# A change to a kernel

A Trainium2 kernel in raw Bass. Each change is traced through the code before it is run; then its result is given, and at the end why.

## The inputs

From the reference program:

~~~python
D_MODEL = 1024
BATCH = 1
SEQ = 256
DEPTH = 1
ATTN_HEADS = 8
HEAD_DIM = 64
ATTN_WIDTH = ATTN_HEADS * HEAD_DIM
IDX_HEADS = 8
IDX_DIM = 32
MAX_TOPK_KEYS = 256
Q_BLOCK = 64
SSD_HEADS = 8
SSD_HEAD_DIM = 64
SSD_WIDTH = SSD_HEADS * SSD_HEAD_DIM
SSD_GROUPS = 2
D_STATE = 128
CONV_WIDTH = 4
CHUNK = 128
MIX_WIDTH = ATTN_WIDTH + SSD_WIDTH
PEER_HEADS = 8
N_KEYS = 128
N_EXPERTS = N_KEYS * N_KEYS
PEER_QUERY_DIM = 256
PEER_HALF = PEER_QUERY_DIM // 2
PEER_SUB_TOPK = 16
PEER_TOPK = 16
TOK_BLOCK = 128
ROPE_THETA = 10000.0
LN_EPS = 1e-5
DEEPNORM_ALPHA = (2 * DEPTH) ** 0.25
DEEPNORM_BETA = (8 * DEPTH) ** -0.25
IN_SIZES = (ATTN_WIDTH, ATTN_WIDTH, ATTN_WIDTH, IDX_HEADS * IDX_DIM, IDX_DIM, IDX_HEADS,
            SSD_WIDTH, SSD_WIDTH + 2 * SSD_GROUPS * D_STATE, SSD_HEADS)
IN_WIDTH = sum(IN_SIZES)
SPLIT_POINTS = tuple(sum(IN_SIZES[:i + 1]) for i in range(len(IN_SIZES) - 1))
XBC_WIDTH = SSD_WIDTH + 2 * SSD_GROUPS * D_STATE
~~~

The reference program's inputs, by name, type and shape:

~~~text
x: float32 [1, 256, 1024]
positions: int32 [1, 256]
w_in: float32 [1, 1024, 3376]
conv_w: float32 [1, 4, 1024]
conv_b: float32 [1, 1024]
dt_bias: float32 [1, 8]
a_log: float32 [1, 8]
d_skip: float32 [1, 8]
ssm_norm_w: float32 [1, 512]
w_out: float32 [1, 1024, 1024]
ln1_g: float32 [1, 1024]
ln1_b: float32 [1, 1024]
peer_wq: float32 [1, 1024, 2048]
peer_k1: float32 [1, 128, 128]
peer_k2: float32 [1, 128, 128]
peer_u: float32 [1, 16384, 1024]
peer_v: float32 [1, 16384, 1024]
ln2_g: float32 [1, 1024]
ln2_b: float32 [1, 1024]
~~~

## The kernel

This version passes the check below. Parts that the changes do not touch are left out, as marked.

~~~python
from contextlib import ExitStack
import concourse.bass as bass
import numpy as np
from concourse import mybir
P = 128
D_MODEL, SEQ = 1024, 256
TILES = SEQ // P
KT = D_MODEL // P
HEADS, HEAD_DIM = 8, 64
ATTN_WIDTH = HEADS * HEAD_DIM
IDX_HEADS, IDX_DIM = 8, 32
TOPK_KEYS = min(256, SEQ // 4)
SSD_HEADS, SSD_WIDTH, GROUPS, CONV_WIDTH = 8, 512, 2, 4
GROUP_HEADS = SSD_HEADS // GROUPS
IDX_COLS = IDX_HEADS * IDX_DIM + IDX_DIM + IDX_HEADS
XBC_WIDTH = SSD_WIDTH + 2 * GROUPS * P
CT = XBC_WIDTH // P
Q0, K0, V0, I0 = 0, ATTN_WIDTH, 2 * ATTN_WIDTH, 3 * ATTN_WIDTH
Z0 = I0 + IDX_COLS
X0 = Z0 + SSD_WIDTH
DT0 = X0 + XBC_WIDTH
PEER_HEADS, N_KEYS, PEER_TOPK = 8, 128, 16
SIDES = 2 * PEER_HEADS
UNITS = TILES * PEER_HEADS
SLOTS = PEER_TOPK
ROPE_THETA, LN_EPS = 10000.0, 1e-5
ALPHA = 2.0 ** 0.25
TWO_PI = 2.0 * np.pi
TWO_PI_HI = 6.28125
TWO_PI_MID = float(np.float32(np.round((TWO_PI - TWO_PI_HI) * 2.0 ** 20) / 2.0 ** 20))
TWO_PI_LO = float(np.float32(TWO_PI - TWO_PI_HI - TWO_PI_MID))
ROUND_MAGIC = 1.5 * 2.0 ** 23
SIN_LIMIT = 3.1415925
NON_CAUSAL, TAKEN, TAKEN_BELOW, NOT_SELECTED = -3.0e38, -3.4e38, -3.2e38, -1.0e30
HALF_FREQS = HEAD_DIM // 2 + IDX_DIM // 2
PSUM_BANKS = 8
def psum_jobs():
    both = range(TILES)
    sums = [[("cum_col", t), ("cum_row", t, 0), ("cum_row", t, 1)] for t in both]
    idx_dots = [[("idx_dot", t, g) for g in range(4)] for t in both]
    logits = [[("logits", t, n) for n in range(4)] for t in both]
    probs = [[("T_p", t, n) for n in range(2 * (t + 1))] for t in both]
    outs = [[("out", t, half) for half in range(2)] for t in both]
    jobs = [("proj_idx", t) for t in both] + [("proj_q", t) for t in both] + [("T_idx", t) for t in both]
# ... lines 45 to 52 stand in the diff
    jobs += [("peer_q", 1, 3), ("key_scores", 1, 2), ("key_scores", 1, 3)]
    for h in range(4, PEER_HEADS):
        jobs += [("peer_q", 0, h), ("key_scores", 0, h), ("peer_q", 1, h), ("key_scores", 1, h)]
# ... lines 56 to 62 stand in the diff
            oldest = [b for b in oldest if b > 1]
        place[job] = oldest.pop(0)
        oldest.append(place[job])
        filled[place[job]] += 1
        uses[job] = filled[place[job]]
    return place, uses, filled
def first_slots():
    start = [10, 11, 12, 13, 14, 15, 1, 10, 11, 12, 13, 5, 14, 15, 0, 1]
    grow = [10, 11, 12, 13, 5, 14, 15, 0, 1, 10, 11, 2, 12, 8, 9, 13]
    ring = [6, 7, 5, 14, 15, 0, 1, 10, 11, 2, 12, 8, 9, 13]
    return start + grow + 2 * ring + ring[:4] + ring[4:] + ring[:4] + [4, 3]
def build_layer(nc, x, x_columns, positions, inv_freq, w_idx, w_in, conv_taps, dt_bias, a_log, d_skip, ssm_norm_w,
                w_out, ln1_g, ln1_b, peer_wq, peer_k1, peer_k2, expert_uv, ln2_g, ln2_b, out):
    f32, i32, u32 = mybir.dt.float32, mybir.dt.int32, mybir.dt.uint32
    ALU, ACT, AX = mybir.AluOpType, mybir.ActivationFunctionType, mybir.AxisListType
    job_bank, job_use, bank_uses = bank_plan()
    early = first_slots()
    EARLY_UNITS = len(early) // SLOTS
    LOOP_FIRST, LOOP_TURNS = PEER_HEADS + 1, 3
    assert LOOP_FIRST + 2 * LOOP_TURNS == UNITS - 1
    LN2_UNIT = 5
    LATE_QUERIES = {4 * 2 + 1 + n: (n % 2, 4 + n // 2) for n in range(2 * (PEER_HEADS - 4))}
    turn = early[-SLOTS:]
    assert len(early) == EARLY_UNITS * SLOTS and sorted(turn) == list(range(SLOTS))
    ctx = ExitStack()
    with ctx:
        def sb(name, words, dtype=f32):
            return ctx.enter_context(nc.sbuf_tensor(name, [P, words], dtype))
        def sem(name):
            return ctx.enter_context(nc.semaphore(name))
        CHUNK, SLOT = KT * 512, 2 * D_MODEL
        arena = sb("arena", SLOTS * SLOT)
        SCRATCH = 0
        def view(tensor, at, *dims):
            size = int(np.prod(dims))
            flat = tensor[:, at:at + size]
            if len(dims) == 2:
                return flat.rearrange("p (a b) -> p a b", a=dims[0])
            if len(dims) == 3:
                return flat.rearrange("p (a b c) -> p a b c", a=dims[0], b=dims[1])
            return flat
        def chunk(position, columns=512):
            return view(arena, position * CHUNK, KT, columns)
        logits = view(arena, SCRATCH, HEADS, SEQ)
        RAW_LEN = SEQ + CONV_WIDTH - 1
        xbc_raw = view(arena, SCRATCH + 2048, CT, RAW_LEN)
        rope_a = view(arena, SCRATCH + 2048, 512)
        rope_b = view(arena, SCRATCH + 2560, 512)
        at = SCRATCH + 2048 + CT * RAW_LEN
        decay = view(arena, at, SSD_HEADS, P)
        turns = view(arena, at, 2 * TILES * HALF_FREQS)
        idx_nat = view(arena, at + 640, TILES, 3 * P)
# ... lines 115 to 131 left out
        rel = [logits, view(mix, 0, HEADS, SEQ)]
# ... lines 133 to 256 left out
        query_order = [job[1:] for job in job_bank if job[0] == "peer_q"]
        score_order = [job[1:] for job in job_bank if job[0] == "key_scores"]
# ... lines 259 to 262 left out
        def queries_of(t, h):
            return peer_q_t[:, query_order.index((t, h)) % PEER_QS, :, :]
# ... lines 265 to 284 left out
        def exp_gate(act, u):
            act.wait_ge(best_ready, u + 1)
            nc.scalar.activation(gate_e[:, :], best[:, :], ACT.Exp, bias=neg_best[:, :],
                                 accum_out=gate_sum[:, :]).then_inc(gate_exp_ready, 1)
        @block.sync
        def _(sp):
# ... lines 291 to 315 left out
            wait_job(sp, ("logits", 1, 3))
# ... lines 317 to 321 left out
            for h in range(4, PEER_HEADS):
                wait_job(sp, ("peer_q", 1, h - 4))
# ... lines 324 to 334 left out
        def _(pool):
# ... lines 336 to 347 left out
            last_readers = {0: ("pv", 1), 2: ("T_y", 1), 3: ("peer_q", 1, 7), 4: ("peer_q", 1, 6), 5: ("proj_v", 1),
                            6: ("out", 1, 1), 7: ("out", 1, 1), 8: ("out", 1, 0), 9: ("out", 1, 0), 10: ("proj_xbc", 1, 0),
                            11: ("proj_xbc", 1, 0), 12: ("proj_xbc", 1, 1), 13: ("proj_xbc", 1, 1), 14: ("proj_z", 1), 15: ("proj_z", 1)}
            def gather_unit(u, parity, n=SLOTS):
# ... lines 352 to 355 left out
                for j, slot in enumerate(slots_of(u)[:n]):
                    if isinstance(u, int) and u == 0 and j == 8:
                        pool.wait_ge(experts_ready, 1)
                    if isinstance(u, int) and u < EARLY_UNITS:
# ... lines 360 to 362 left out
                        if slot in before:
                            pool.wait_ge(slot_used, len(before) - before[::-1].index(slot))
# ... lines 365 to 395 left out
        def _(pe):
# ... lines 397 to 402 left out
            def project(job, name, t, width=512, ks=range(KT)):
                if ks[0] == 0:
                    wait_bank(pe, job)
                for k in ks:
                    if name == "idx" and k % 2 == 0:
                        pe.wait_ge(idx_in[k // 2], 32)
                    last = mm(bank(job)[:, 0:width], lhsT=x_t[:, k, t * P:(t + 1) * P], rhs=weight_rows(name, k, width),
                              start=k == 0, stop=k == KT - 1)
                if ks[-1] == KT - 1:
                    last.then_inc(full(job), 1)
            def project_xbc(t, n, blocks=range(4)):
                job = ("proj_xbc", t, n)
                if blocks[0] == 0:
                    wait_bank(pe, job)
                for c in blocks:
                    for k in range(KT):
                        last = mm(bank(job)[:, c * P:(c + 1) * P], lhsT=weight_rows(f"xbc{n}", k)[:, c * P:(c + 1) * P],
                                  rhs=x_t[:, k, t * P:(t + 1) * P], start=k == 0, stop=k == KT - 1)
                if blocks[-1] == 3:
                    last.then_inc(full(job), 1)
            def transposed_qk(s, t):
                pe.wait_ge(qk_nat_ready[s], t + 1)
                transposes(("T_qk", s, t), [qk_nat[t][:, s, n * P:(n + 1) * P] for n in range(4)])
# ... lines 426 to 436 left out
            def running_sums(t):
                job = ("cum_col", t)
                wait_bank(pe, job)
                mm(bank(job)[:, 0:SSD_HEADS], lhsT=upper[:, :], rhs=dta[:, t * SSD_HEADS:(t + 1) * SSD_HEADS],
                   start=True, stop=True).then_inc(full(job), 1)
                for half in range(2):
                    job = ("cum_row", t, half)
                    wait_bank(pe, job)
                    for n in range(4):
                        col = t * SSD_HEADS + 4 * half + n
                        last = mm(bank(job)[:, n * P:(n + 1) * P], lhsT=dta[:, col:col + 1].broadcast_to([P, P]),
                                  rhs=upper[:, :], start=True, stop=True)
                    last.then_inc(full(job), 1)
            def logits_of(t, some=range(4)):
                pe.wait_ge(qk_t_ready, 2 * t + 2)
                nk = (t + 1) * P
                for n in some:
                    job = ("logits", t, n)
# ... lines 455 to 469 left out
            def transposed_probs(t):
                pe.wait_ge(probs_ready, t + 1)
                for n in range(2 * (t + 1)):
                    kb, half = n // 2, n % 2
                    transposes(("T_p", t, n), [logits[:, 4 * half + h, kb * P:(kb + 1) * P] for h in range(4)])
# ... lines 475 to 512 left out
            def transposed_h(t, half):
                pe.wait_ge(h_ready, 2 * t + half + 1)
                transposes(("T_h", t, half), [x_sb[:, t, k * P:(k + 1) * P] for k in range(4 * half, 4 * half + 4)])
            def queries(t, h):
                job = ("peer_q", t, h)
                pe.wait_ge(w_in_sem[f"wq{h}"], 16)
                for n in range(2):
                    job = ("first_q",) if (t, h, n) == (0, 0, 0) else ("peer_q", t, h)
# ... lines 521 to 529 left out
            def carry_state():
                job = ("state",)
# ... lines 532 to 538 left out
            def scores_of_keys(t, h):
                job = ("key_scores", t, h)
                if (t, h) == (0, 0):
                    job = ("first_scores",)
# ... lines 543 to 546 left out
                job, sides = ("key_scores", t, h), range((t, h) == (0, 0), 2)
                pe.wait_ge(peer_q_ready, query_order.index((t, h)) + 1)
# ... lines 549 to 584 left out
                            last.then_inc(half_back[half], 1)
                    if j < SLOTS - 1:
                        last.then_inc(slot_used, 1)
            def spread_ln2(part):
                job = ("ln2", part)
                pe.wait_ge(ln2_in, 2 * 16)
                wait_bank(pe, job)
                mm(bank(job)[:, :], lhsT=ident[0:4, part:part + 1].broadcast_to([4, P]), rhs=ln2_rows[0:4, :],
                   start=True, stop=True).then_inc(full(job), 1)
            def sum_group(u, g):
                sum_slots(u, u // PEER_HEADS, slot_groups(u)[g], first_unit=u % PEER_HEADS == 0)
            ATTN, SSD = range(0, 4), range(4, 8)
            pe.wait_ge(consts_ready, 4)
            for t in range(TILES):
                project(("proj_idx", t), "idx", t, IDX_COLS + SSD_HEADS)
            pe.wait_ge(w_in_sem["q"], 32)
            for t in range(TILES):
                project(("proj_q", t), "q", t)
            for t in range(TILES):
                pe.wait_ge(idx_nat_ready, t + 1)
                transposes(("T_idx", t), [idx_nat[:, t, n * P:(n + 1) * P] for n in range(3)])
            pe.wait_ge(keys_in, 3 * 16)
            pe.wait_ge(w_in_sem["k"], 16)
            project(("proj_k", 0), "k", 0)
            index_dots(0)
            project(("proj_k", 1), "k", 1)
            transposed_qk(0, 0)
            transposed_qk(1, 0)
            index_dots(1)
            pe.wait_ge(dta_ready, 1)
            running_sums(0)
            logits_of(0)
            for n in range(2):
                pe.wait_ge(w_in_sem[f"xbc{n}"], 16)
                project_xbc(0, n)
            transposed_probs(0)
            pe.wait_ge(w_in_sem["v"], 16)
            project(("proj_v", 0), "v", 0)
            pe.wait_ge(w_in_sem["z"], 16)
            project(("proj_z", 0), "z", 0, ks=range(0, 2))
            pe.wait_ge(silu_ready, 2)
            cb_and_xs(0)
            attend(0)
            project(("proj_z", 0), "z", 0, ks=range(2, 6))
            transposed_attention(0)
            y_diagonal(0)
            project(("proj_z", 0), "z", 0, ks=range(6, KT))
            project_out(0, 0, ATTN)
            transposed_y(0)
            project_out(0, 1, ATTN)
            for half in range(2):
                project_out(0, half, SSD)
# ... lines 637 to 653 stand in the diff
            queries(0, 1)
            scores_of_keys(0, 1)
            project(("proj_v", 1), "v", 1, ks=range(0, 4))
            sum_group(0, 1)
            project(("proj_v", 1), "v", 1, ks=range(4, KT))
            sum_group(0, 2)
            attend(1)
            pe.wait_ge(silu_ready, 4)
            cb_and_xs(1)
            job = ("y_off",)
            pe.wait_ge(state_ready, 1)
            wait_bank(pe, job)
            for g in range(GROUPS):
                last = mm(bank(job)[:, g * 256:(g + 1) * 256], lhsT=xbc[:, 6 + g, P:SEQ],
                          rhs=state_t[:, g * 256:(g + 1) * 256], start=True, stop=True)
            last.then_inc(full(job), 1)
            sum_group(0, 3)
            transposed_attention(1)
            y_diagonal(1)
            queries(0, 2)
            sum_group(0, 4)
            scores_of_keys(0, 2)
            project_out(1, 0, ATTN)
            sum_group(0, 5)
            project_out(1, 1, ATTN)
            transposed_y(1)
            sum_group(0, 6)
            project_out(1, 0, SSD)
            sum_group(0, 7)
            sum_group(1, 0)
            project_out(1, 1, SSD)
            sum_group(1, 1)
            sum_group(1, 2)
            queries(0, 3)
            sum_group(1, 3)
            scores_of_keys(0, 3)
            transposed_h(1, 0)
            transposed_h(1, 1)
            sum_group(1, 4)
            queries(1, 0)
            sum_group(1, 5)
            queries(1, 1)
            scores_of_keys(1, 0)
            sum_group(1, 6)
            queries(1, 2)
            scores_of_keys(1, 1)
            sum_group(1, 7)
            queries(1, 3)
            scores_of_keys(1, 2)
            for u in range(2, PEER_HEADS - 1):
                for g in range(4):
# ... lines 705 to 731 left out
        def _(act):
# ... lines 733 to 769 left out
            def take_qk(s, t):
                job, now = ("T_qk", s, t), slice(t * P, (t + 1) * P)
# ... lines 772 to 777 left out
            def take_xbc(t, n):
                job, now = ("proj_xbc", t, n), slice(t * P, (t + 1) * P)
# ... lines 780 to 791 left out
            def silu_z(t):
                job = ("proj_z", t)
# ... lines 794 to 803 left out
            def exp_decay(t):
                act.wait_ge(decay_arg_ready, t + 1)
                if t == 0:
                    run(to_end[:, :], to_end[:, :], ACT.Exp)
                else:
                    run(exp_cum[:, :], cum[:, SSD_HEADS:], ACT.Exp)
                run(decay, decay, ACT.Exp).then_inc(decay_ready, 1)
            def exp_logits(t):
                nk = (t + 1) * P
                act.wait_ge(logits_ready, t + 1)
                for h in range(HEADS):
                    last = run(logits[:, h, 0:nk], logits[:, h, 0:nk], ACT.Exp, bias=row_max[:, h:h + 1],
                               accum_out=row_sum[:, t * HEADS + h:t * HEADS + h + 1])
                last.then_inc(probs_ready, 1)
            def take_probs(t):
                wait_job(act, ("T_p", t, 2 * t + 1))
                for n in range(2 * (t + 1)):
                    job = ("T_p", t, n)
                    wait_job(act, job)
                    half = n % 2
                    run(probs_t[t][:, n // 2, 4 * half:4 * half + 4, :], bank_view(job, 4, P), ACT.Copy).then_inc(free(job), 1)
                    act.wait_ge(free(job), use(job))
                    act.sem_inc(probs_t_ready, 1)
# ... lines 827 to 838 left out
            def take_b():
                job = ("T_b",)
# ... lines 841 to 844 left out
            def take_state():
                job = ("state",)
# ... lines 847 to 850 left out
            def take_h(t):
                for half in range(2):
                    job = ("T_h", t, half)
# ... lines 854 to 857 left out
            def take_queries(t, h):
                job = ("peer_q", t, h)
                n = query_order.index((t, h))
                if n >= PEER_QS:
                    wait_job(act, ("key_scores", *query_order[n - PEER_QS]))
# ... lines 863 to 866 left out
            def take_scores(t, h):
                job = ("key_scores", t, h)
# ... lines 869 to 872 left out
            def weigh_slots(u, parity, g):
                last, group = isinstance(u, int) and u == UNITS - 1, slot_groups(u)[g]
                part = slice(group[0], group[-1] + 1)
                act.wait_ge(dots_ready, groups_done(u, g))
                run(gelu[:, parity, part], dots[:, parity, part], ACT.Gelu).then_inc(gelu_ready, 1)
                if g == 0:
                    act.wait_ge(gate_ready, u + 1)
                act.wait_ge(gelu_ready, groups_done(u, g))
                for j in group:
                    done = run(weight[:, parity, j:j + 1], gelu[:, parity, j:j + 1], ACT.Copy, scale=gate[:, parity, j:j + 1])
                done.then_inc(weight_ready, 1)
                act.wait_ge(weight_ready, groups_done(u, g))
                for j in group:
                    if last:
                        if j >= 8:
                            act.wait_ge(slot_used, u * SLOTS + j - 7)
                        run(diag[:, j % 8, :], ident[:, :], ACT.Copy, scale=weight[:, parity, j:j + 1]).then_inc(diag_ready, 1)
                    else:
                        at = slots_of(u)[j] * SLOT + D_MODEL
                        run(arena[:, at:at + D_MODEL], arena[:, at:at + D_MODEL], ACT.Copy,
                            scale=weight[:, parity, j:j + 1]).then_inc(scaled_ready, 1)
# ... lines 894 to 897 left out
                        ACT.Copy).then_inc(sum_copied[half], 1)
            def take_ln2(part):
                job = ("ln2", part)
                wait_job(act, job)
                act.wait_ge(ln1_done, 1)
                run(ln_rows[:, part * 512:(part + 1) * 512], bank(job)[:, :], ACT.Copy).then_inc(free(job), 1)
                act.wait_ge(free(job), use(job))
                act.sem_inc(ln2_ready, 1)
            def weigh_unit(u, parity):
                last = isinstance(u, int) and u == UNITS - 1
                if not last:
                    exp_gate(act, u + 1)
                for g in range(len(slot_groups(u))):
                    weigh_slots(u, parity, g)
                    if last and g == 1:
                        copy_sum(TILES - 1)
                    if isinstance(u, int) and u == PEER_HEADS and g == 0:
                        copy_sum(0)
                    if isinstance(u, int) and u == PEER_HEADS and g == 2:
                        root_of_variance(TILES)
            take_index_dots(0)
            take_qk(0, 0)
            take_qk(1, 0)
            take_index_dots(1)
            exp_decay(0)
            exp_logits(0)
            act.wait_ge(keys_in, 3 * 16)
            act.wait_ge(scratch_roped, 1)
            take_xbc(0, 0)
            silu_xbc(0, 0)
            take_xbc(0, 1)
            take_probs(0)
            silu_xbc(0, 1)
            take_v(0)
            take_mixed("T_attn", 0, attn_t_ready, 0)
            silu_z(0)
            root_of_squares(0)
            take_mixed("T_y", 4, y_t_ready, 0)
            take_qk(0, 1)
            take_qk(1, 1)
            take_b()
            root_of_variance(0)
            take_h(0)
            job = ("first_q",)
            wait_job(act, job)
            run(queries_of(0, 0)[:, 0, :], bank(job)[:, 0:P], ACT.Copy).then_inc(free(job), 1)
            act.wait_ge(free(job), use(job))
            act.sem_inc(first_side_taken, 1)
            job = ("peer_q", 0, 0)
            wait_job(act, job)
            run(queries_of(0, 0)[:, 1, :], bank(job)[:, P:2 * P], ACT.Copy).then_inc(free(job), 1)
# ... lines 949 to 962 stand in the diff
            take_queries(0, 1)
            take_scores(0, 1)
            weigh_slots(0, 0, 1)
            weigh_slots(0, 0, 2)
            take_v(1)
            exp_gate(act, 1)
            weigh_slots(0, 0, 3)
            take_mixed("T_attn", 0, attn_t_ready, 1)
            weigh_slots(0, 0, 4)
            take_queries(0, 2)
            root_of_squares(1)
            take_scores(0, 2)
# ... lines 975 to 984 stand in the diff
            take_queries(0, 3)
            weigh_slots(1, 1, 4)
            take_scores(0, 3)
            take_h(1)
            weigh_slots(1, 1, 5)
            take_queries(1, 0)
            weigh_slots(1, 1, 6)
            take_queries(1, 1)
            take_scores(1, 0)
            weigh_slots(1, 1, 7)
            take_queries(1, 2)
            take_scores(1, 1)
            for u in range(2, PEER_HEADS - 1):
                exp_gate(act, u + 1)
                for g in range(4):
                    weigh_slots(u, u % 2, g)
                    if (u, g) == (2, 0):
                        take_queries(1, 3)
                        take_scores(1, 2)
                    if (u, g) == (2, 1):
                        take_scores(1, 3)
                    if 4 * u + g - 1 in LATE_QUERIES:
                        take_scores(*LATE_QUERIES[4 * u + g - 1])
                    if 4 * u + g in LATE_QUERIES:
                        take_queries(*LATE_QUERIES[4 * u + g])
                    if u == LN2_UNIT:
                        take_ln2(g)
            act.wait_ge(decay_masked, TILES)
            run(alpha_ident[:, :], ident[:, :], ACT.Copy, scale=ALPHA).then_inc(alpha_ready, 1)
            for u in range(PEER_HEADS - 1, LOOP_FIRST):
                weigh_unit(u, u % 2)
            with act.Fori(0, LOOP_TURNS) as i:
                for n in range(2):
                    weigh_unit(2 * i + LOOP_FIRST + n, (LOOP_FIRST + n) % 2)
            weigh_unit(UNITS - 1, 1)
            root_of_variance(2 * TILES - 1)
        @block.vector
        def _(dve):
            count = [0, 0]
            def link(ins):
                count[0] += 1
                ins.then_inc(vec_step, 1)
                dve.wait_ge(vec_step, count[1] + count[0])
            def link_to_search(ins):
                link(ins)
                dve.sem_inc(searches, 1)
            tt, ts, stt = nc.vector.tensor_tensor, nc.vector.tensor_scalar, nc.vector.scalar_tensor_tensor
            copy = nc.vector.tensor_copy
            def bank_view(job, *dims):
                n = int(np.prod(dims))
                flat = bank(job)[:, 0:n]
# ... lines 1036 to 1129 left out
            def decay_argument(t):
                mine = slice(t * SSD_HEADS, (t + 1) * SSD_HEADS)
                job = ("cum_col", t)
                wait_job(dve, job)
                link(copy(cum[:, mine], bank(job)[:, 0:SSD_HEADS]))
                dve.sem_inc(free(job), 1)
                if t:
                    wait_job(dve, ("y_diag", t - 1))
                for half in range(2):
                    job = ("cum_row", t, half)
                    wait_job(dve, job)
                    if t == 0:
                        link(tt(to_end[:, 4 * half:4 * half + 4], bank(job)[:, P - 1:4 * P:P], cum[:, 4 * half:4 * half + 4], ALU.subtract))
                    for n in range(4):
                        h = 4 * half + n
                        ins = ts(decay[:, h, :], bank(job)[:, n * P:(n + 1) * P], cum[:, t * SSD_HEADS + h:t * SSD_HEADS + h + 1],
                                 0.0, ALU.subtract, ALU.min)
                    ins.then_inc(free(job), 1)
                    dve.wait_ge(free(job), use(job))
                dve.sem_inc(decay_arg_ready, 1)
            def take_logits(t):
# ... lines 1151 to 1153 left out
                for n in range(4):
                    job = ("logits", t, n)
                    wait_job(dve, job)
                    h = pairs_of(n)[0]
                    stt(logits[:, h:h + 3:2, 0:nk], bank_view(job, 2, nk), HEAD_DIM ** -0.5,
# ... lines 1159 to 1162 left out
            def take_row_max(t):
                nk = (t + 1) * P
                link(nc.vector.tensor_reduce(row_max[:, :], logits[:, :, 0:nk], AX.X, ALU.max))
# ... lines 1166 to 1230 left out
                add_mixed(t, half, halves[half])
                link(nc.vector.bn_stats(stats[:, 6 * half:6 * half + 6], x_sb[:, t, halves[half]]))
            def sum_stats(t, half):
                dve.wait_ge(half_back[half], 1 + 2 * t)
                link(nc.vector.bn_stats(stats[:, 6 * half:6 * half + 6], banks[SUM_BACK + half][:, :]))
            def centre(t, summed=False):
                link(nc.vector.bn_aggr(moments[:, :], stats[:, :]))
                ts(rstd[:, :], moments[:, 1:2], LN_EPS, None, ALU.add).then_inc(var_ready, 1)
                for half, part in enumerate(halves):
                    source = banks[SUM_BACK + half][:, :] if summed else x_sb[:, t, part]
                    ins = stt(x_sb[:, t, part], source, moments[:, 0:1], ln_gb[:, 0, part], ALU.subtract, ALU.mult)
                link(ins)
                if summed:
                    dve.sem_inc(sum_added, 2)
            def spread(t, n, done):
                dve.wait_ge(std_ready, n + 1)
                link(nc.vector.reciprocal(rstd[:, :], rstd[:, :]))
                for part in halves:
                    stt(x_sb[:, t, part], x_sb[:, t, part], rstd[:, :], ln_gb[:, 1, part], ALU.mult, ALU.add).then_inc(done, 1)
            def normalise(t, n, done, summed=False):
                centre(t, summed)
                spread(t, n, done)
            def add_mixed(t, half, part):
                job = ("out", t, half)
                wait_job(dve, job)
                stt(x_sb[:, t, part], x_sb[:, t, part], ALPHA, bank(job)[:, :], ALU.mult, ALU.add).then_inc(free(job), 1)
                dve.wait_ge(free(job), use(job))
            rope_qk(0, 0)
            rope_qk(0, 1)
            dve.wait_ge(keys_in, 3 * 16)
            rope_qk(1, 0)
            sum_scores(0)
            select_keys(0, range(0, 2))
            rope_qk(1, 1)
            select_keys(0, range(2, TOPK_KEYS // 8))
            dve.sem_inc(scratch_roped, 1)
            link(nc.vector.memset(xbc_raw[:, :, 0:CONV_WIDTH - 1], 0.0))
            decay_argument(0)
            take_logits(0)
            sum_scores(1)
            convolve(0, 0)
            select_keys(1, range(0, 3))
            convolve(0, 1)
            select_keys(1, range(3, 5))
            source_side(0)
            take_attention(0)
            select_keys(1, range(5, 7))
            dve.wait_ge(ln1_in, 3 * 16)
            take_ssd(0)
            scale_ssd(0)
            select_keys(1, range(7, TOPK_KEYS // 8))
            dve.wait_ge(x_in, 16)
# ... lines 1283 to 1289 stand in the diff
                first = isinstance(u, int) and u == 0
                if first:
                    halves_of = [bank(("first_scores",))[:, 0:P], bank(("key_scores", 0, 0))[:, P:2 * P]]
                    wait_job(dve, ("first_scores",))
                elif isinstance(u, int):
                    sides = scores_at(u).rearrange("p (s k) -> p s k", s=2)
                    halves_of = [sides[:, s, :] for s in range(2)]
                else:
                    sides = side_scores
                    halves_of = [sides[:, s, :] for s in range(2)]
                    link(copy(sides.rearrange("p a b -> p (a b)"), scores_at(u)))
                dve.sem_inc(searches, 1)
                for s in range(2):
                    if first and s == 1:
                        wait_job(dve, ("key_scores", 0, 0))
                        dve.sem_inc(searches, 1)
                    ins = nc.vector.max(top_v[:, s, 0:8], halves_of[s])
                link_to_search(ins)
                for s in range(2):
                    nc.vector.max_index(top_i[:, s, 0:8], top_v[:, s, 0:8], halves_of[s])
                for s in range(2):
                    ins = nc.vector.match_replace(side_rest[:, s, :], top_v[:, s, 0:8], halves_of[s], TAKEN)
                link_to_search(ins)
                if first:
                    dve.sem_inc(free(("first_scores",)), 1)
                    dve.sem_inc(free(("key_scores", 0, 0)), 1)
                    dve.sem_inc(scores_ready, 1)
                for s in range(2):
                    ins = nc.vector.max(top_v[:, s, 8:16], side_rest[:, s, :])
                link_to_search(ins)
                for s in range(2):
                    nc.vector.max_index(top_i[:, s, 8:16], top_v[:, s, 8:16], side_rest[:, s, :])
            def name_experts(parity, some):
                n = len(some)
                part = slice(some[0], some[-1] + 1)
                nc.vector.tensor_single_scalar(pos_ij[:, 0, part], best_pos[:, part], 4, ALU.logical_shift_right)
                link(nc.vector.tensor_single_scalar(pos_ij[:, 1, part], best_pos[:, part], 15, ALU.bitwise_and))
                link(copy(pos_ijf[:, :, part], pos_ij[:, :, part]))
                oh = view(scores_two, 0, 2, n, 16)
                for s in range(2):
                    ins = tt(oh[:, s, :, :], pos_ijf[:, s, part].unsqueeze(2).broadcast_to([P, n, 16]),
                             iota16[:, :].unsqueeze(1).broadcast_to([P, n, 16]), ALU.is_equal)
                link(ins)
                link(tt(oh, oh, top_if[:, :, :].unsqueeze(2).broadcast_to([P, 2, n, 16]), ALU.mult))
                link(nc.vector.tensor_reduce(picked[:, :, part], oh, AX.X, ALU.add))
                return stt(expert[:, parity, part], picked[:, 0, part], float(N_KEYS), picked[:, 1, part], ALU.mult, ALU.add)
            def route_first_pairs():
                link(tt(cand, top_v[:, 0, :].unsqueeze(2).broadcast_to([P, 16, 16]),
                        top_v[:, 1, :].unsqueeze(1).broadcast_to([P, 16, 16]), ALU.add))
                flat = cand.rearrange("p a b -> p (a b)")
                copy(top_if[:, :, :], top_i[:, :, :])
                link_to_search(nc.vector.max(best[:, 0:8], flat))
# ... lines 1342 to 1351 left out
            def route_pairs(parity):
                link(tt(cand, top_v[:, 0, :].unsqueeze(2).broadcast_to([P, 16, 16]),
                        top_v[:, 1, :].unsqueeze(1).broadcast_to([P, 16, 16]), ALU.add))
                flat = cand.rearrange("p a b -> p (a b)")
                copy(top_if[:, :, :], top_i[:, :, :])
                link_to_search(nc.vector.max(best[:, 0:8], flat))
                nc.vector.max_index(best_pos[:, 0:8], best[:, 0:8], flat)
                link_to_search(nc.vector.match_replace(cand_rest, best[:, 0:8], flat, TAKEN))
                link(nc.vector.max(best[:, 8:16], cand_rest))
                ts(neg_best[:, :], best[:, 0:1], -1.0, None, ALU.mult).then_inc(best_ready, 1)
                link(nc.vector.max_index(best_pos[:, 8:16], best[:, 8:16], cand_rest))
                nc.vector.tensor_single_scalar(pos_ij[:, 0, :], best_pos[:, :], 4, ALU.logical_shift_right)
                link(nc.vector.tensor_single_scalar(pos_ij[:, 1, :], best_pos[:, :], 15, ALU.bitwise_and))
                link(copy(pos_ijf[:, :, :], pos_ij[:, :, :]))
                oh = one_hot.rearrange("p s k c -> p (s k) c")
                link(tt(oh, pos_ijf[:, :, :].rearrange("p s k -> p (s k)").unsqueeze(2).broadcast_to([P, 32, 16]),
                        iota16[:, :].unsqueeze(1).broadcast_to([P, 32, 16]), ALU.is_equal))
                link(tt(one_hot, one_hot, top_if[:, :, :].unsqueeze(2).broadcast_to([P, 2, 16, 16]), ALU.mult))
                link(nc.vector.tensor_reduce(picked[:, :, :].rearrange("p s k -> p (s k)"), oh, AX.X, ALU.add))
                stt(expert[:, parity, :], picked[:, 0, :], float(N_KEYS), picked[:, 1, :], ALU.mult, ALU.add).then_inc(experts_ready, 1)
            def finish_gate(u, parity):
                dve.wait_ge(gate_exp_ready, u + 1)
                link(nc.vector.reciprocal(gate_sum[:, :], gate_sum[:, :]))
                ts(gate[:, parity, :], gate_e[:, :], gate_sum[:, :], None, ALU.mult).then_inc(gate_ready, 1)
            def dot_slots(u, tile, parity, g):
                for j in slot_groups(u)[g]:
                    slot = slots_of(u)[j]
                    dve.wait_ge(rows_in[slot], 16 * fills(u, j))
                    rows = arena[:, slot * SLOT:slot * SLOT + D_MODEL]
                    ins = stt(rows, x_rows[:, bass.ds(tile * D_MODEL, D_MODEL)], 1.0, rows,
                              ALU.mult, ALU.mult, accum_out=dots[:, parity, j:j + 1])
                ins.then_inc(dots_ready, 1)
            def dot_unit(u, tile, parity):
                last = isinstance(u, int) and u == UNITS - 1
                if not last:
                    route_sides(u + 1)
                    route_pairs(1 - parity)
                crossing = isinstance(u, int) and u == PEER_HEADS
                for g in range(len(slot_groups(u))):
                    dot_slots(u, tile, parity, g)
                    if g == 0 and not last:
                        finish_gate(u + 1, 1 - parity)
                    if crossing and g == 1:
                        sum_stats(0, 0)
                    if crossing and g == 2:
                        sum_stats(0, 1)
                        dve.wait_ge(ln2_ready, 4)
                        centre(0, summed=True)
                if crossing:
                    spread(0, TILES, result_ready)
            def scores_in(t, h):
                dve.wait_ge(scores_ready, score_order.index((t, h)) + 1)
            route_sides(0)
            route_first_pairs()
            finish_gate(0, 0)
            convolve(1, 0)
# ... lines 1408 to 1413 stand in the diff
            route_pairs(1)
            dot_slots(0, 0, 0, 3)
            take_attention(1)
            source_side(1)
            dot_slots(0, 0, 0, 4)
            take_ssd(1)
            dot_slots(0, 0, 0, 5)
            scale_ssd(1)
            finish_gate(1, 1)
            scores_in(0, 2)
# ... lines 1424 to 1432 stand in the diff
            centre(1)
            dot_slots(1, 0, 1, 3)
            spread(1, 1, h_ready)
            finish_gate(2, 0)
            for g in range(4, 8):
                dot_slots(1, 0, 1, g)
            dve.wait_ge(h_ready, 2 * TILES)
            dve.sem_inc(ln1_done, 1)
            for u in range(2, LOOP_FIRST):
                scores_in((u + 1) // PEER_HEADS, (u + 1) % PEER_HEADS)
                before = count[0]
                dot_unit(u, u // PEER_HEADS, u % 2)
                if u < PEER_HEADS:
                    per_unit = count[0] - before + 1
            dve.wait_ge(scores_ready, len(score_order))
            base = count[1]
            with dve.Fori(0, LOOP_TURNS) as i:
                for n in range(2):
                    count[1] = base + i * 2 * per_unit
                    dot_unit(2 * i + LOOP_FIRST + n, 1, (LOOP_FIRST + n) % 2)
            count[1] = base + (LOOP_TURNS - 1) * 2 * per_unit
            for part in range(2):
                ins = ts(last_rows[:, :, part], expert[:, 1, SLOTS - 2:], 2.0, float(part), ALU.mult, ALU.add)
            ins.then_inc(last_rows_ready, 1)
            dot_unit(UNITS - 1, TILES - 1, 1)
            for half in range(2):
                sum_stats(TILES - 1, half)
            normalise(TILES - 1, 2 * TILES - 1, result_ready, summed=True)
def kernel(**inputs):
    import concourse.bacc as bacc
    from concourse.bass_utils import run_bass_kernel_spmd
    row = lambda name: np.ascontiguousarray(np.asarray(inputs[name])[0])
    freqs = lambda d: (np.float32(ROPE_THETA) ** (-np.arange(0, d, 2, dtype=np.float32) / np.float32(d))).astype(np.float32)
    x, w_in = row("x"), row("w_in")
    arrays = {"x": x, "x_columns": np.ascontiguousarray(x.T), "positions": row("positions")}
    arrays["inv_freq"] = np.concatenate([freqs(HEAD_DIM), freqs(IDX_DIM)])
    arrays["w_idx"] = np.concatenate([w_in[:, I0:Z0], w_in[:, DT0:]], axis=1)
    taps = np.concatenate([row("conv_w"), row("conv_b")[None]]).reshape((CONV_WIDTH + 1) * CT, P)
    for name in ("w_in", "conv_taps", "dt_bias", "a_log", "d_skip", "ssm_norm_w", "w_out",
                 "ln1_g", "ln1_b", "peer_wq", "peer_k1", "peer_k2"):
        arrays[name] = np.ascontiguousarray(taps.T) if name == "conv_taps" else row(name)
    for name in ("peer_k1", "peer_k2"):
        arrays[name] = np.ascontiguousarray(arrays[name].T)
    by_head = arrays["peer_wq"].reshape(KT, P, PEER_HEADS, 2 * P).transpose(2, 1, 0, 3)
    arrays["peer_wq"] = np.ascontiguousarray(by_head).reshape(PEER_HEADS, P, KT * 2 * P)
    arrays["expert_uv"] = np.concatenate([row("peer_u"), row("peer_v")], axis=1)
    arrays["ln2_g"], arrays["ln2_b"] = row("ln2_g"), row("ln2_b")
    nc = bacc.Bacc("TRN2", target_bir_lowering=False, num_devices=1)
    args = [nc.dram_tensor(f"in_{n}", a.shape, mybir.dt.from_np(a.dtype), kind="ExternalInput").ap() for n, a in arrays.items()]
    out = nc.dram_tensor("out", (SEQ, D_MODEL), mybir.dt.float32, kind="ExternalOutput").ap()
    build_layer(nc, *args, out)
    got = run_bass_kernel_spmd(nc, [{f"in_{n}": a for n, a in arrays.items()}], core_ids=[0])
    return got.results[0]["out"].reshape(1, SEQ, D_MODEL)
~~~

## The check

Each version is built for the chip and then run in the instruction-level simulator with its race detector on. The run must end, and the outputs must be finite and agree with the reference within bounds. A version can fail by a data race, a semaphore race, a deadlock, NaN or inf, wrong values, a read of memory that it has not written, or a refusal by the build. The simulator fills memory that was never written with NaN and refuses most reads of bytes that still belong to an earlier tile.

## Change 1, to the kernel above

~~~diff
--- before.py
+++ after.py
@@ -45,8 +45,8 @@
     jobs += [("proj_k", 0)] + idx_dots[0] + [("proj_k", 1), ("T_qk", 0, 0), ("T_qk", 1, 0)] + idx_dots[1] + sums[0] + logits[0]
     jobs += [("proj_xbc", 0, 0), ("proj_xbc", 0, 1)] + probs[0] + [("proj_v", 0), ("proj_z", 0), ("cb", 0), ("T_xs", 0), ("pv", 0)]
     jobs += [("T_attn", 0), ("y_diag", 0), ("out", 0, 0), ("T_y", 0), ("out", 0, 1)]
-    jobs += [("T_qk", 0, 1), ("T_qk", 1, 1), ("T_b",)] + sums[1] + logits[1][0:2] + [("T_h", 0, 0), ("T_h", 0, 1)] + logits[1][2:4]
-    jobs += [("first_q",), ("peer_q", 0, 0), ("first_scores",), ("state",), ("key_scores", 0, 0), ("proj_xbc", 1, 0), ("proj_xbc", 1, 1)] + probs[1] + [("proj_z", 1), ("peer_q", 0, 1)]
+    jobs += [("T_qk", 0, 1), ("T_qk", 1, 1), ("T_b",)] + logits[1][0:2] + [("T_h", 0, 0), ("T_h", 0, 1)] + logits[1][2:4]
+    jobs += [("first_q",), ("proj_xbc", 1, 0), ("peer_q", 0, 0), ("first_scores",), ("state",), ("key_scores", 0, 0), ("proj_xbc", 1, 1)] + [("proj_z", 1)] + sums[1] + probs[1] + [("peer_q", 0, 1)]
     jobs += [("key_scores", 0, 1), ("proj_v", 1), ("pv", 1), ("cb", 1), ("T_xs", 1), ("y_off",), ("T_attn", 1), ("y_diag", 1), ("peer_q", 0, 2)]
     jobs += [("key_scores", 0, 2), ("out", 1, 0), ("out", 1, 1), ("T_y", 1), ("peer_q", 0, 3), ("key_scores", 0, 3)]
     jobs += [("T_h", 1, 0), ("T_h", 1, 1), ("peer_q", 1, 0), ("peer_q", 1, 1), ("key_scores", 1, 0), ("peer_q", 1, 2), ("key_scores", 1, 1)]
@@ -56,7 +56,7 @@
     return jobs + [("ln2", part) for part in range(4)]
 def bank_plan():
     jobs = psum_jobs()
-    sums_from = jobs.index(("peer_q", 0, 1))
+    sums_from = jobs.index(("cum_col", 1))
     place, uses, filled, oldest = {}, {}, [0] * PSUM_BANKS, list(range(PSUM_BANKS))
     for n, job in enumerate(jobs):
         if n == sums_from:
@@ -637,17 +637,18 @@
             transposed_qk(0, 1)
             transposed_qk(1, 1)
             transposes(("T_b",), [xbc[:, 4 + g, 0:P] for g in range(GROUPS)])
-            running_sums(1)
             logits_of(1, range(0, 2))
+            project_xbc(1, 0, range(0, 1))
             transposed_h(0, 0)
             transposed_h(0, 1)
             logits_of(1, range(2, 4))
             queries(0, 0)
             scores_of_keys(0, 0)
-            project_xbc(1, 0)
+            project_xbc(1, 0, range(1, 4))
             project_xbc(1, 1)
+            project(("proj_z", 1), "z", 1)
+            running_sums(1)
             transposed_probs(1)
-            project(("proj_z", 1), "z", 1)
             for n in range(2):
                 pe.wait_ge(bank_free[n], bank_uses[n])
             sum_group(0, 0)
@@ -949,14 +950,14 @@
             act.wait_ge(free(job), use(job))
             act.sem_inc(peer_q_ready, 1)
             wait_job(act, ("out", 0, 1))
-            exp_decay(1)
             take_state()
             take_xbc(1, 0)
             exp_logits(1)
             exp_gate(act, 0)
             take_xbc(1, 1)
+            weigh_slots(0, 0, 0)
             take_probs(1)
-            weigh_slots(0, 0, 0)
+            exp_decay(1)
             silu_z(1)
             silu_xbc(1, 0)
             silu_xbc(1, 1)
@@ -975,10 +976,10 @@
             weigh_slots(0, 0, 5)
             weigh_slots(0, 0, 6)
             take_mixed("T_y", 4, y_t_ready, 1)
-            exp_gate(act, 2)
             weigh_slots(0, 0, 7)
             weigh_slots(1, 1, 0)
             weigh_slots(1, 1, 1)
+            exp_gate(act, 2)
             weigh_slots(1, 1, 2)
             root_of_variance(1)
             weigh_slots(1, 1, 3)
@@ -1283,7 +1284,6 @@
             for half in range(2):
                 half_stats(0, half)
             normalise(0, 0, h_ready)
-            decay_argument(1)
             take_logits(1)
             dve.sem_inc(searches, 1)
             def route_sides(u):
@@ -1408,6 +1408,7 @@
             dot_slots(0, 0, 0, 0)
             convolve(1, 1)
             dot_slots(0, 0, 0, 1)
+            decay_argument(1)
             scores_in(0, 1)
             route_sides(1)
             dot_slots(0, 0, 0, 2)
@@ -1424,9 +1425,9 @@
             route_sides(2)
             dot_slots(0, 0, 0, 6)
             dot_slots(0, 0, 0, 7)
-            route_pairs(0)
             dot_slots(1, 0, 1, 0)
             dot_slots(1, 0, 1, 1)
+            route_pairs(0)
             dot_slots(1, 0, 1, 2)
             for half in range(2):
                 half_stats(1, half)
~~~

### Trace

1. Hunks in order.
- Job list: `sums[1]` moves from before `logits[1][0:2]` to after `("proj_z", 1)`; `("proj_xbc", 1, 0)` moves to just after `first_q`; `("proj_z", 1)` now precedes `probs[1]`. This changes PSUM banks and use counts.
- `bank_plan`: banks 0 and 1 leave the rotation at `("cum_col", 1)` instead of `("peer_q", 0, 1)`.
- PE: `project_xbc(1, 0)` is split into block 0 and blocks 1 to 3; `proj_z` 1 and `running_sums(1)` now precede `transposed_probs(1)`.
- ACT: `exp_decay(1)` moves after `take_probs(1)`; `weigh_slots(0, 0, 0)` moves before it.
- ACT: `exp_gate(act, 2)` moves behind `weigh_slots(1, 1, 1)`.
- DVE: `decay_argument(1)` moves from before `take_logits(1)` to after `dot_slots(0, 0, 0, 1)`.
- DVE: `route_pairs(0)` moves behind two dots of unit 1.

2. Bank plan by hand. All of `bank_plan` is printed across diff and kernel: `place[job] = oldest.pop(0)`, then append, so bank = index mod 8 until the filter. Indices: proj_idx 0-1, proj_q 2-3, T_idx 4-5, proj_k0 6, idx_dot0 7-10, proj_k1 11, T_qk 12-13, idx_dot1 14-17, sums0 18-20, logits0 21-24, xbc0 25-26, T_p0 27-28, proj_v0 29, proj_z0 30, cb 31, T_xs 32, pv 33, T_attn 34, y_diag 35, out00 36, T_y 37, out01 38. Then T_qk 39-40, T_b 41, logits 42-43, T_h 44-45, logits 46-47, first_q 48, xbc10 49, peer_q00 50, first_scores 51, state 52, key_scores00 53, xbc11 54, proj_z1 55, cum_col1 56.

3. At index 56 `oldest` is [0..7]; the filter leaves [2..7]. So cum_col1 takes bank 2, the two cum_row1 jobs take 3 and 4, and T_p(1,0..3) take 5, 6, 7, 2. The previous holders of those four are key_scores00 (5), xbc11 (6), proj_z1 (7) and cum_col1 (2).

4. Does the split `project_xbc(1, 0, range(0, 1))` upset bank order? xbc10 is in bank 1, previously T_b (41). PE issued T_b earlier, and ACT's `take_b()` follows two `take_qk` calls whose inputs PE has also issued. The blocks write disjoint 128-column parts, and the intervening jobs hold other banks: T_h 4 and 5, logits 6 and 7, first_q 0, peer_q00 2. Each block's first matmul with `start` at k = 0 clears written bits bank-wide by the Trainium skill's PSUM page, but earlier blocks are finished sums, and only bits are cleared. This closes.

5. Can `running_sums(1)` get its banks? Bank 2 needs peer_q00 freed, taken by ACT before `take_state()`. Bank 3 needs first_scores, freed by DVE in `route_sides(0)`. Bank 4 needs state, taken by `take_state()`. None needs a later PE job. It proceeds.

6. Can ACT pass `weigh_slots(0, 0, 0)`? It waits for `dots_ready`, from DVE's `dot_slots(0, 0, 0, 0)`. That follows `route_first_pairs`, `finish_gate(0, 0)` (fed by `exp_gate(act, 0)`, earlier on ACT) and `convolve(1, 0)` (its `take_xbc(1, 0)` is earlier too). Slots 10 and 11 depend on `("proj_xbc", 1, 0)`. No dependence on T_p appears in the printed lines.

7. Can `transposed_probs(1)` finish? T_p(1,0) needs key_scores00 freed by DVE; T_p(1,1) needs xbc11 taken by `take_xbc(1, 1)`, ahead of the weighing. T_p(1,2) is in bank 7, held by proj_z1. The only printed consumer of `("proj_z", t)` is ACT's `silu_z(t)`. ACT now runs:
`take_probs(1)`, `exp_decay(1)`, `silu_z(1)`.
Could `take_probs(1)` advance without T_p(1,2)? Its first line is `wait_job(act, ("T_p", t, 2 * t + 1))`, so it waits for T_p(1,3) before any copy. PE emits n = 0, 1, 2, 3 in order, so T_p(1,3) cannot be issued before T_p(1,2).
ACT therefore waits on PE for T_p(1,3), and PE waits for bank 7, which only the later `silu_z(1)` frees. The bodies of `wait_bank`, `transposes` and `silu_z` are left out; the bank protocol elsewhere gives one release per use after the reader.

8. Did the older order have this loop? There T_p1 had indices 58-61 in banks 2-5, behind logits(1,3), first_q, peer_q00 and first_scores, and proj_z1 came afterward. The cycle is new.

9. DVE's moved `decay_argument(1)` follows available sums; it frees cum_col1, so bank 2 is not the obstacle. Its decay range is words 4120 to 5143, inside slot 2, whose gather waits for `("T_y", 1)`; that closes against the gather. `exp_decay(1)` still waits `decay_arg_ready`.

10. `route_pairs(0)` and `exp_gate(act, 2)` move on two engines. ACT's gate waits `best_ready` 3 after weighing unit 1 group 1, whose dots precede `route_pairs(0)`; `finish_gate(2, 0)` comes later. No cycle there.

11. Ranking: the bank 7 cycle is met on every schedule, before `sum_group(0, 0)`. The forecast is a hang with PE at T_p(1,2) and ACT at the T_p(1,3) wait.

Verdict before the run: it deadlocks (chance of passing: 4 in 100).

### Result

The version deadlocked.

~~~text
DeadlockException: Deadlock detected!
simulate(): machine quiescent with 21 timeline(s) still parked — deadlock:
  Core 0: ACT waits for PE, PE waits for ACT.
  The program has branches, so an instruction said to be still to come may never run.
  Core 0: ACT is stuck at I-4005 (EventSemaphore, just before kernel.py:825): bank_full2 (Sem102) is 8 and must be >= 9. PE I-1587 (Matmult, kernel.py:401) would add 1, but comes 7 instructions after I-1579, where PE is stuck; 7 more instructions would add to it.
  Core 0: PE is stuck at I-1579 (Matmult, kernel.py:401): bank_free7 (Sem115)
~~~

## Trying a fix

Step 7 found this cycle. bank_full2 at 8, needing 9, is ACT's wait for T_p(1,3), bank 2's ninth use. PE's cut-off bank_free7 line is T_p(1,2) behind proj_z1. Placing sums[1] before proj_z1 gives T_p(1,2) a bank that DVE frees, and keeps proj_z1 early.

~~~diff
--- before.py
+++ after.py
@@ -47,5 +47,5 @@
     jobs += [("T_attn", 0), ("y_diag", 0), ("out", 0, 0), ("T_y", 0), ("out", 0, 1)]
     jobs += [("T_qk", 0, 1), ("T_qk", 1, 1), ("T_b",)] + logits[1][0:2] + [("T_h", 0, 0), ("T_h", 0, 1)] + logits[1][2:4]
-    jobs += [("first_q",), ("proj_xbc", 1, 0), ("peer_q", 0, 0), ("first_scores",), ("state",), ("key_scores", 0, 0), ("proj_xbc", 1, 1)] + [("proj_z", 1)] + sums[1] + probs[1] + [("peer_q", 0, 1)]
+    jobs += [("first_q",), ("proj_xbc", 1, 0), ("peer_q", 0, 0), ("first_scores",), ("state",), ("key_scores", 0, 0), ("proj_xbc", 1, 1)] + sums[1] + [("proj_z", 1)] + probs[1] + [("peer_q", 0, 1)]
     jobs += [("key_scores", 0, 1), ("proj_v", 1), ("pv", 1), ("cb", 1), ("T_xs", 1), ("y_off",), ("T_attn", 1), ("y_diag", 1), ("peer_q", 0, 2)]
     jobs += [("key_scores", 0, 2), ("out", 1, 0), ("out", 1, 1), ("T_y", 1), ("peer_q", 0, 3), ("key_scores", 0, 3)]
@@ -647,6 +647,6 @@
             project_xbc(1, 0, range(1, 4))
             project_xbc(1, 1)
+            running_sums(1)
             project(("proj_z", 1), "z", 1)
-            running_sums(1)
             transposed_probs(1)
             for n in range(2):
~~~

The sums take banks 7, 2, 3 and proj_z1 takes 4; T_p(1,0..3) keep 5, 6, 7, 2. Banks 7 and 2 are freed by decay_argument(1), whose two preceding dots need no T_p. Bank 4 next serves key_scores(0,1), after silu_z(1) on ACT. All other jobs keep their banks. The left-out Pool waits and scratch reuse may hide a second fault, the main remaining risk. Chance of passing: 80 in 100.

The patched version passed the check.

The pass confirms that the cycle is gone and that no second fault hides behind it in the simulator; the patched version was not run on a chip. The patch cures the fault. It gives up one part of the change: `proj_z` 1 now follows the sums on PE, and so waits behind their banks. Moving it behind the T_p jobs, both in the job list and on PE, should also break the cycle (not run), but would take back its early place.

## Why change 1 failed

A bank may be refilled only after its last reader, so that reader must not stand on its engine behind a wait for the refill. This follows from the kernel's own bank protocol. The original kernel was protected by having PE issue T_p before `proj_z` 1, so no probability job waited for `silu_z(1)`. The Trainium skill's page on debugging hangs names unsatisfiable semaphore waits as a cause, so a chip would hang too (not run).

The trace in hindsight. The forecast was right. Step 7 decided it, using the banks of step 3, and step 8's account of the older order agrees with a recount. Step 4's list of intervening jobs omits first_scores, state and key_scores00, in banks 3, 4 and 5, which does not alter its finding. Step 7 leaned on the left-out bodies of `wait_bank`, `transposes` and `silu_z`, and the two parked semaphores bear it out. Step 9's slot 2 guard rests partly on left-out gather lines. The patched version keeps the moves of steps 4, 6, 9 and 10 and passes, which settles them for the simulator only. Step 5's banks belong to the failing version: in the patched version the sums hold 7, 2 and 3.

To carry over. When a change reorders PSUM jobs or their issue on PE, recompute each job's bank and compare the consumer's order. The reader that frees a bank must not stand on its engine behind a wait for the job that refills that bank, or for a job that PE issues after it. A consumer that first waits for the last job of a group waits for every bank of the group at once.
